# A change to a kernel

A Trainium2 kernel in Tile. Each change is traced through the code before it is run; then its result is given, and at the end why.

## The inputs

From the reference program:

~~~python
D_MODEL = 1024
BATCH = 1
SEQ = 128
DEPTH = 2
DEC_BATCH = 1
DEC_SEQ = 512
PAST_LEN = 128
GRID_W = 64
N_MIXERS = 2
N_A_LAYERS = (DEPTH + 1) // 2
N_B_LAYERS = DEPTH // 2
EXPAND = 2
E_WIDTH = EXPAND * D_MODEL
CHUNK_A = 128
G_A = 8
H_B = 8
D_K = 128
D_V = E_WIDTH // H_B
KW = H_B * D_K
VW = H_B * D_V
CONV_K = 5
CHUNK_B = 64
B_IN_WIDTH = 2 * KW + 2 * VW + 4 * H_B
DEEPNORM_ALPHA = (2.0 * DEPTH) ** 0.25
DEEPNORM_BETA = (8.0 * DEPTH) ** -0.25
LN_EPS = 1e-6
POS_BASE = 10000.0
kernel_name = "hybrid_gmlp_deltanet_diffusion_step"
_first_inputs = setup_inputs
_narrow_inputs = setup_inputs
~~~

The reference program's inputs, by name, type and shape:

~~~text
x_prompt: float32 [1, 128, 1024]
x_sample: float32 [1, 512, 1024]
state_delta: float32 [1, 1, 2, 8, 128, 256]
c: float32 [1, 1024]
c_ctx: float32 [1024]
w_ada: float32 [2, 1024, 3072]
b_ada: float32 [2, 3072]
ln_g: float32 [2, 1024]
ln_b: float32 [2, 1024]
a_w_in: float32 [1, 1024, 6144]
a_ln_g: float32 [1, 2048]
a_ln_b: float32 [1, 2048]
a_w_s: float32 [1, 8, 128, 128]
a_b_s: float32 [1, 8, 128]
a_w_out: float32 [1, 2048, 1024]
b_w_in: float32 [1, 1024, 6176]
b_conv_w: float32 [1, 5, 4096]
b_A_log: float32 [1, 2, 8]
b_dt_bias: float32 [1, 2, 8]
b_norm_g: float32 [1, 256]
b_w_out: float32 [1, 2048, 1024]
~~~

## The kernel

This version passes the check below. Parts that the changes do not touch are left out, as marked.

~~~python
import contextlib
import math
import concourse.bass as bass
import concourse.tile as tile
from concourse import mybir
F32 = mybir.dt.float32
F32R = mybir.dt.float32r
F16 = mybir.dt.float16
AF = mybir.ActivationFunctionType
ALU = mybir.AluOpType
PSUM = bass.MemoryType.PSUM
P = 128
D = 1024
E = 2048
KC = D // P
EC = E // P
NPR = 128
NSA = 512
NT = NPR + NSA
TT = NT // P
HALF = NT // 2
H = 8
DV = 256
CONV = 5
PADN = NT + 2
LN_EPS = 1e-6
ALPHA = (2.0 * 2) ** 0.25
GA = 0.7978845608028654
GB = 0.044715
LV = 7
COUNT = {"pp": 2, "pt": 2, "px": 1, "ps": 3}
WHERE = ("pp", "pp", "pt", "pt", "ps"), ("px", "ps", "ps", "pp", "pp", "pt")
ZLAG = 1
RAWS = 3
HIS = 2
MANUAL = False
NDUM = 1
TUB, U16B, OB, YB, EVLAG = 6, 9, 8, 6, 1
AB = 2
KVB, UQB = 3, 3
SCAN = (0.0, 1.0)
PROMPT = (0, 1)
CONV_AT, CONV_LEN, POST_AT, POST_LEN, NORM_AT, GATE_AT, GATE_STEP = 1.0, 1.0, 2.0, 1.0, 0.0, 2.0, 0.5
ORDER, CAT, CSTEP, CLEN = (0, 1, 2, 3, 4), 0.0, 0.1, 0.6
EXB = 1
TAP0 = 1
EARLY = 2
TAIL, LEFT = 8, 704
TAILA, LOA = 4, (0, 1)
LOB = (1,), (1,)
YLO = (1,)
NFIRST, AHEAD0, XAHEAD, GSQ = 10, 10, 4, 3
GATES = (-1.9, -1.05)
GACT = 0
FILL_LO = (1, 1)
NSPLIT = 4
SPLIT_AT = (1, 1)
def f32(ap):
    return ap.bitcast(F32)
def two(ap):
    return ap.rearrange("p (a b) -> p a b", a=2)
def tok(c):
    s = 0 if c == 0 else 2 + c * P
    return slice(s, s + P)
SLOTS = (("z", -1, 4), ("z", -1, 5), ("head", 2, 0), ("head", 2, 1), ("head", 2, 2), ("head", 2, 3))
PIECES = {"scan": 40, "chunk": 35, "norm_o": 4, "gate_z": 4, "conv": 8, "post_k": 12, "post_q": 6, "post_v": 5, "gates": 32, "residual": 7}
def stages():
    n = len(SLOTS)
    parts = []
    for w in range(-2, H + 1):
        at = lambda d: 0 <= w + d < H
        add = lambda f, arg, t0, t1, k=None: parts.append((f, arg, k or PIECES[f], w + t0, w + t1))
        slots = SLOTS
        if w == H - 2:
            slots = tuple(("z", d, q) for d in (-1, 0, 1) for q in (4, 5))
        elif w > H - 2:
            slots = ()
        for i, (kind, d, q) in enumerate(slots):
            if at(d):
                add("project_" + kind, (w + d, q), i / n, (i + 1) / n, 17)
                if kind == "head":
                    add("conv", (w + d, q), (i + CONV_AT) / n, (i + CONV_AT + CONV_LEN) / n)
                    add(("post_k", "post_q", "post_v", "post_v")[q], (w + d, q), (i + POST_AT) / n,
                        (i + POST_AT + POST_LEN) / n)
        if w == -2:
            add("gates", (), GATES[0] + 2, GATES[1] + 2)
        if w == -1:
            for i in range(TT):
                add("residual", (i,), i / TT, (i + 1) / TT)
        if at(0):
            add("scan", (w,), *SCAN)
        if at(1):
            for i, c in enumerate(ORDER):
                add("chunk", (w + 1, c), CAT + i * CSTEP, CAT + i * CSTEP + CLEN)
        if at(-1):
            add("norm_o", (w - 1,), NORM_AT / n, (NORM_AT + 1) / n)
            for j in range(2):
                add("gate_z", (w - 1, 4 + j), (GATE_AT + GATE_STEP * j) / n, (GATE_AT + 0.5 + GATE_STEP * j) / n)
    return parts
def turns(parts):
    return [i for _, i in sorted((f + (k + 0.5) / n * (t - f), i) for i, (_, _, n, f, t) in enumerate(parts)
                                 for k in range(n))]
class Stream:
    def __init__(self, k, pool, raws, his, lo_engines):
        self.k, self.pool, self.raws, self.his = k, pool, raws, his
        self.lo_engines = lo_engines
        self.items, self.raw, self.parts, self.size, self.at = [], [], [], [], 0
        self.first, self.ahead, self.late = [], raws, {}
        self.split_ahead = his
    def add(self, ap, split=True):
        self.items.append((ap, split))
    def load_to(self, last):
        k, nc = self.k, self.k.nc
        while len(self.raw) < min(last, len(self.items)):
            ap, split = self.items[len(self.raw)]
            size = 1
            for d in ap.shape[1:]:
                size *= d
            if len(self.raw) < len(self.first):
                w = self.first[len(self.raw)]
            else:
                w = k.t(self.pool, [P, D], F32, "wraw", bufs=self.raws)
            dst = w[:, 0:size]
# ... lines 124 to 129 left out
    def split_to(self, last):
        for i in range(max(0, self.at - 1), min(last, len(self.raw))):
            if self.items[i][1] and self.parts[i] is None:
                for _ in self.pieces(i, 1):
                    pass
# ... lines 135 to 142 left out
        self.parts[i] = hl
# ... lines 144 to 149 left out
    def take(self, n=1, lazy=False):
        self.load_to(self.at + self.ahead)
        self.split_to(self.at + (n if lazy else self.split_ahead))
        out = [self.parts[i] or self.raw[i] for i in range(self.at, self.at + n)]
        self.at += n
        return out[0] if n == 1 else out
class Places:
    def __init__(self, **kw):
        self.__dict__.update(kw)
class Trunk:
    def __init__(self, tc, a, o, dbg=None):
        self.tc, self.nc, self.a, self.o = tc, tc.nc, a, o
        self.dbg = dbg
        self.n = 0
    def name(self, s):
        self.n += 1
        return f"{s}_{self.n}"
    def t(self, pool, shape, dt, tag, bufs=None):
        kw = {} if bufs is None else {"bufs": bufs}
        return pool.tile(shape, dt, tag=tag, name=self.name(tag), **kw)
    def pool(self, name, bufs=1, **kw):
        return self.tc.tile_pool(name=name, bufs=bufs, reuse_waits="tile", **kw)
    def dram(self, shape, name):
        return self.tc.dram_tile(shape, F32, name=self.name(name))
    def split(self, hi, lo, src, e_lo=None):
        self.nc.scalar.copy(hi, src)
        (e_lo or self.nc.vector).tensor_tensor(lo, src, f32(hi), op=ALU.subtract)
    def mm3(self, out, l_hi, l_lo, r_hi, r_lo, start, stop):
        mm = self.nc.tensor.matmul
        mm(out, l_hi, r_hi, start=start, stop=False)
        mm(out, l_lo, r_hi, start=False, stop=False)
        mm(out, l_hi, r_lo, start=False, stop=stop)
    def transpose(self, out, src, ident):
        self.nc.tensor.transpose(out, src, ident)
    def rstd(self, sp, var, eps, n=1):
        nc = self.nc
        ve = self.t(sp, [P, n], F32, f"ve{n}")
        nc.vector.tensor_scalar(ve, var, eps, None, op0=ALU.add)
        r = self.t(sp, [P, n], F32, f"rs{n}")
        nc.gpsimd.tensor_tensor(r, ve, self.mhalf[:, 0:n], op=ALU.pow)
        return r
    def gelu2(self, sp, dst, u, n):
        nc = self.nc
        sq = self.t(sp, [P, 512], F32, "gsq", bufs=GSQ)[:, 0:n]
        nc.scalar.activation(sq, u, AF.Square)
        nc.gpsimd.tensor_scalar(sq, sq, GB, 1.0, op0=ALU.mult, op1=ALU.add)
        nc.vector.tensor_tensor(sq, u, sq, op=ALU.mult)
        nc.scalar.activation(sq, sq, AF.Tanh, scale=GA)
        nc.vector.scalar_tensor_tensor(dst, sq, 1.0, u, op0=ALU.add, op1=ALU.mult)
    def constants(self, cp, keep):
        nc, a, t = self.nc, self.a, self.t
        load = nc.sync.dma_start
# ... lines 202 to 224 left out
    def late_constants(self, cp):
        nc, a, t = self.nc, self.a, self.t
        self.ident = t(cp, [P, P], F32, "ident")
        nc.sync.dma_start(self.ident, a["ident"])
        self.gate_d = [self.dram([2, D], "gate") for _ in range(2)]
        self.n1 = [self.dram([P, D], "n1") for _ in range(TT)]
        self.x1 = [self.dram([P, D], "x1") for _ in range(TT)]
    def mod_block(self, sp, pp):
        nc, t = self.nc, self.t
        ps = t(pp, [P, 512], F32, "pmod")
        wa = self.ws.take(2)
        for i in range(2):
            w = wa[i].rearrange("p (k n) -> p k n", k=4)
            for j in range(4):
                nc.tensor.matmul(ps[32 * j : 32 * j + 32, 0:256], self.sil[:, 4 * i + j, :], w[:, j, :],
                                 start=(i == 0), stop=(i == 1), tile_position=(0, 32 * j))
        m = t(sp, [P, 256], F32, "modsb")
        nc.scalar.copy(m, ps[:, 0:256])
        return m
    def mod_shift_scale(self, sp, pp, layer, kc):
        nc = self.nc
        m = self.mod_block(sp, pp)
        pt = self.t(pp, [P, 512], F32, "pmod")
        for s in range(2):
            nc.tensor.matmul(pt[:, 2 * s : 2 * s + 2], m[:, s * P : (s + 1) * P], self.sel2, start=True, stop=True)
        for s in range(2):
            nc.vector.tensor_scalar(self.st[:, layer, kc, s, :], pt[:, 2 * s : 2 * s + 2],
                                    self.b_ada1[:, layer, kc, s : s + 1], None, op0=ALU.add)
    def mod_gate(self, sp, pp, layer, blk):
        nc, t = self.nc, self.t
        m = self.mod_block(sp, pp)
        pg = t(pp, [P, 512], F32, "pmod")
        nc.tensor.matmul(pg[0:2, 0:256], self.sel2, m, start=True, stop=True)
        g = t(sp, [2, 256], F32, "grow")
        cols = slice(blk * 256, (blk + 1) * 256)
        b = t(sp, [2, 256], F32, "gb")
        nc.sync.dma_start(b, self.a["b_adag"][layer : layer + 1, cols].broadcast_to([2, 256]))
        nc.vector.tensor_tensor(g, pg[0:2, 0:256], b, op=ALU.add)
        nc.sync.dma_start(self.gate_d[layer][:, cols], g)
# ... lines 264 to 383 left out
    def out_phase(self, layer, o):
        nc, t = self.nc, self.t
        rt = [t(o.pc, [P, D], F32, f"r{i}") for i in range(TT)]
        gates = [t(o.pc, [P, 2, 512], F32, f"gate{hf}") for hf in range(2)]
# ... lines 388 to 393 left out
        for hf in range(2):
            if layer:
                self.ws.lo_engines = [(nc.gpsimd, nc.vector)[i] for i in LOB[hf]]
            pt = [[(slice(512 // n * j, 512 // n * (j + 1)), o.acc(hf, i + j)) for j in range(n)]
                  for i in range(TT) for n in (1 + hf * (i == TT - 1),)]
            def mms(i, kc, ys, w, part):
                sl = slice(i * P, (i + 1) * P)
                for cols, p in part:
                    self.mm3(p[:, 0 : cols.stop - cols.start], ys[0][:, sl], ys[1][:, sl],
                             w[0][:, kc % 2, cols], w[1][:, kc % 2, cols], kc == 0, kc == EC - 1)
            def done(i, cols, p):
                n = cols.stop - cols.start
                at = hf * 512 + cols.start
                res = rt[i][:, at : at + n]
                tmp = t(o.ps, [P, 512], F32, "otmp", bufs=2)[:, 0:n]
                nc.vector.tensor_tensor(tmp, p[:, 0:n], gates[hf][:, min(i, 1), cols], op=ALU.mult)
                if layer == 0:
                    nc.vector.scalar_tensor_tensor(res, res, ALPHA, tmp, op0=ALU.mult, op1=ALU.add)
                else:
                    (nc.vector if hf else nc.gpsimd).tensor_tensor(res, res, tmp, op=ALU.add)
                if hf:
                    count(i, at, n)
            def count(i, at, n):
                for k in range(at, at + n, 256):
                    nc.vector.bn_stats(stats[:, i, k // 256, :], rt[i][:, k : k + 256])
# ... lines 419 to 448 left out
    def shift(self, sp, mean, r):
        nm = self.t(sp, [P, 1], F32, "onm", bufs=2)
        self.nc.vector.scalar_tensor_tensor(nm, mean, -1.0, r, op0=ALU.mult, op1=ALU.mult)
        return nm
    def load_residual(self, o, layer, i, r):
        nc, a, t = self.nc, self.a, self.t
        if layer == 0:
            nc.sync.dma_start(r, a["x"][i * P : (i + 1) * P, :])
            if i > 0:
                p = t(o.ps, [P, D], F32, "pos", bufs=2)
                nc.sync.dma_start(p, a["pos"][(i - 1) * P : i * P, :])
                nc.gpsimd.tensor_tensor(r, r, p, op=ALU.add)
        else:
            nc.sync.dma_start(r, self.x1[i])
    def ln_rows(self, pool, layer, tag):
        nc, t = self.nc, self.t
        r = t(pool, [P, 2, D], F32, tag)
        nc.sync.dma_start(r, self.a["ln"][layer : layer + 1].broadcast_to([P, 2, D]))
        return r
    def out_a(self, y):
# ... lines 469 to 476 left out
        nc.vector.tensor_tensor(bs, bs, st[:, :, 0, :], op=ALU.add)
        with (self.pool("o_pa", 6, space=PSUM) as ppa, self.pool("o_pt", 2, space=PSUM) as pp,
              self.pool("o_y", 6) as py, self.pool("o_s", 2) as ps, self.pool("o_r", 1) as pc):
            o = Places(pc=pc, ps=ps, tail=TAILA)
            for i in range(1, TAILA // 2 - 1):
                self.ws.late[self.ws.at + EC - i] = lambda: [t(pc, [P, D], F32R, x, bufs=TAILA // 2 - 2)
                                                             for x in ("lhi", "llo")]
            o.acc = lambda hf, i: t(ppa, [P, 512], F32, "pacc")
            def get(hf, kc):
                hi, lo = (t(py, [P, NT], F32R, x) for x in ("yhi", "ylo"))
                self.split(hi, lo, y[:, kc, :])
                return hi, lo
            def finish(i, n, mean, r):
                nm = self.shift(ps, mean, r)
# ... lines 491 to 495 left out
                for q in range(2):
                    pt = t(pp, [P, 4, P], F32, "ptr")
                    ks = slice(4 * q, 4 * q + 4)
                    for j in range(4):
                        kc = 4 * q + j
                        self.transpose(pt[:, j, :], n[:, kc * P : (kc + 1) * P], self.ident)
                    for j in range(4):
                        kc = 4 * q + j
                        scale, bias = gs[:, kc, c : c + 1], bs[:, kc, c : c + 1]
                        if j % 2:
                            nc.vector.tensor_scalar(h[:, kc, :], pt[:, j, :], scale, bias, op0=ALU.mult, op1=ALU.add)
                        else:
                            nc.scalar.activation(h[:, kc, :], pt[:, j, :], AF.Identity, scale=scale, bias=bias)
                    self.split(self.hT_hi[:, ks, sl], self.hT_lo[:, ks, sl], h[:, ks, :], (nc.vector, nc.gpsimd)[LOA[q]])
            o.get, o.finish = get, finish
            self.out_phase(0, o)
    def layer_b(self):
        self.ws.ahead, self.ws.split_ahead = self.ws.raws, self.ws.his
        tc, nc, a, t, pool = self.tc, self.nc, self.a, self.t, self.pool
        self.ws.lo_engines = [nc.gpsimd] * FILL_LO[0] + [nc.vector] * FILL_LO[1]
        self.y_d = [self.dram([P, NT], "yd") for _ in range(EC)]
        self.e_d = self.dram([P, TT, H, P], "ed")
        self.kv_d = [self.dram([P, TT, P + DV], "kvd") for _ in range(H)]
        with contextlib.ExitStack() as banks, pool("b_c") as bc:
            self.banks = {kind: banks.enter_context(pool(f"b_{kind}", n, space=PSUM)) for kind, n in COUNT.items()}
            self.masks = t(bc, [P, 4, P], F32, "masks")
            nc.sync.dma_start(self.masks, a["masks"])
            self.wm = t(bc, [P, LV + 1, 2, P], F16, "wm")
            nc.sync.dma_start(self.wm, a["wm"])
            self.ones = t(bc, [P, 1], F32, "ones")
            nc.vector.memset(self.ones, 1.0)
            self.id16 = t(bc, [P, P], F16, "id16")
            nc.scalar.copy(self.id16, self.ident)
            self.convw = t(bc, [P, H, 4, CONV], F32, "convw")
            nc.sync.dma_start(self.convw, a["convw"])
            self.ngT = t(bc, [P, 2], F32, "ngT")
            nc.sync.dma_start(self.ngT, a["ngT"])
            nc.vector.tensor_scalar(self.ngT, self.ngT, 0.5, None, op0=ALU.mult)
            self.scal = t(bc, [P, 6, TT, H], F32, "scal")
            self.neg = t(bc, [P, 2, TT, H], F32, "neg")
            self.beta = t(bc, [P, TT, 2, H], F32, "beta")
            with pool("b_1", 1) as self.b1, pool("b_2", 2) as self.b2, contextlib.ExitStack() as self.last:
                self.bg = self.last.enter_context(pool("b_g", 1))
                self.lnb = self.ln_rows(self.bg, 0, "lnb0")
                nc.scalar.mul(self.lnb, self.lnb, ALPHA)
                self.xp = [t(self.b1, [P, NT + 6], F32, f"xp{i}") for i in range(2)]
                for x in self.xp:
                    nc.gpsimd.memset(x, 0.0)
                self.nxp = 0
                self.kq, self.ch, self.oo, self.ssq, self.acc, self.zz, self.f = {}, {}, {}, {}, {}, {}, {}
                with (tc.manual_schedule() if MANUAL else contextlib.nullcontext()):
                    parts = stages()
                    gens = [getattr(self, f)(*arg) for f, arg, *_ in parts]
                    count = [0] * len(gens)
                    for i in turns(parts):
                        count[i] += self.step(gens[i], parts[i]) is None
                    for i, g in enumerate(gens):
                        count[i] += sum(1 for _ in g)
                        want = count[i] + 1
                        if parts[i][2] != want:
                            print("PIECES", parts[i], want)
                self.last.close()
                self.out_b()
    def bank(self, kind, shape):
        return self.t(self.banks[kind], shape, F32, kind)
    def step(self, gen, part):
        return next(gen, 1)
    def residual(self, i):
        nc, t = self.nc, self.t
        for k in range(2):
            n = t(self.bg, [P, D // 2], F32, "rn", bufs=3)
            cols = slice(k * D // 2, (k + 1) * D // 2)
            nc.sync.dma_start(n, self.n1[i][:, cols])
            yield
            nc.vector.tensor_tensor(n, n, self.lnb[:, 0, cols], op=ALU.mult)
            yield
            nc.vector.tensor_tensor(n, n, self.lnb[:, 1, cols], op=ALU.add)
            nc.sync.dma_start(self.x1[i][:, cols], n)
            yield
    def gates(self):
        nc, a, t = self.nc, self.a, self.t
        sp = self.bg
# ... lines 578 to 580 left out
        for n in range(2):
            ps = self.bank("pp", [P, 512])
            for kc in range(KC):
                sl = slice(n * HALF, (n + 1) * HALF)
                self.mm3(ps[0:32, 0:HALF], w_hi[:, kc, :], w_lo[:, kc, :], self.hT_hi[:, kc, sl],
                         self.hT_lo[:, kc, sl], kc == 0, kc == KC - 1)
            nc.scalar.copy(abT[:, n * HALF : (n + 1) * HALF], ps[0:32, 0:HALF])
            yield
        pa = self.bank("pt", [P, TT, 2, 2 * H])
        for c in range(TT):
            self.transpose(pa[:, c], abT[:, c * P : (c + 1) * P], self.ident[0:32, 0:32])
        yield
        rows = t(sp, [P, 2, 2 * H], F32, "abrow")
        nc.sync.dma_start(rows, a["arow"].broadcast_to([P, 2, 2 * H]))
        bcast = lambda r: r[:, None, :].broadcast_to([P, TT, 2 * H])
        shape = [P, TT, 2 * H]
        x = t(sp, shape, F32, "gx")
        nc.vector.tensor_tensor(x, pa[:, :, 0, :], bcast(rows[:, 1]), op=ALU.add)
        bt = self.beta.rearrange("p c d h -> p c (d h)")
        nc.scalar.activation(bt, pa[:, :, 1, :], AF.Tanh, scale=0.5)
        nc.vector.tensor_scalar(bt, bt, 0.5, 0.5, op0=ALU.mult, op1=ALU.add)
# ... lines 602 to 608 left out
        nc.vector.tensor_tensor(e, e, d, op=ALU.mult)
        s2 = t(sp, shape, F32, "gs2")
        nc.vector.tensor_tensor(s2, e, e, op=ALU.mult)
        acc = t(sp, shape, F32, "gacc")
        nc.vector.tensor_scalar(acc, s2, 2.0 / 15.0, 2.0 / 13.0, op0=ALU.mult, op1=ALU.add)
        for k in (11, 9, 7, 5, 3, 1):
            nc.vector.tensor_tensor(acc, acc, s2, op=ALU.mult)
            nc.vector.tensor_scalar(acc, acc, 2.0 / k, None, op0=ALU.add)
        nc.vector.tensor_tensor(acc, acc, e, op=ALU.mult)
# ... lines 618 to 629 left out
        for q, (lhs, dr) in enumerate(((m[:, 2], 0), (m[:, 3], 1), (m[:, 0], 0), (m[:, 1], 1), (ones, 0), (ones, 1))):
# ... lines 631 to 677 left out
    def project_head(self, h, q):
        nc = self.nc
        xp = self.xp[self.nxp % 2]
        self.nxp += 1
        self.acc[h, q] = xp
        def evac(n, ps):
            if n == 0:
                nc.scalar.copy(xp[:, 2 : 2 + NPR], ps[:, 0:NPR])
                nc.scalar.copy(xp[:, 4 + NPR : 4 + HALF], ps[:, NPR:HALF])
            else:
                nc.scalar.copy(xp[:, 4 + HALF : 4 + NT], ps[:, 0:HALF])
        yield from self.project(evac)
    def conv(self, h, q):
        nc, t = self.nc, self.t
        xp = self.acc[h, q]
# ... lines 693 to 710 left out
    def gap(self, xp):
        self.nc.gpsimd.memset(xp[:, 2 + NPR : 4 + NPR], 0.0)
    def squares(self, s, xp, dst):
        nc = self.nc
        sq = xp[:, 2 : 2 + PADN]
        nc.scalar.activation(sq, s, AF.Square)
        yield
        for c in range(TT):
            nc.tensor.matmul(dst[:, c : c + 1], sq[:, tok(c)], self.ones, start=True, stop=True)
        self.gap(xp)
        yield
    def sumsq(self, src, dst):
        junk = self.t(self.b1, [P, 256], mybir.dt.bfloat16, "junk")
        n = src.shape[-1]
        self.nc.scalar.activation(junk[:, 0:n], src, AF.Square, accum_out=dst)
    def flip(self, src, c0):
        p = self.bank("px", [P, 4, P])
        n = TT - 1 if c0 else 1
        for c in range(n):
            self.transpose(p[:, c, :], src(c0 + c), self.ident)
        return p[:, 0:n, :]
    def post_k(self, h, q):
        nc, t = self.nc, self.t
        b1, b2 = self.b1, self.b2
        s, xp = self.acc[h, q]
        hi, lo = self.kq[h] = [t(b1, [P, TT, 2, P], F32R, x, bufs=3) for x in ("kqh", "kql")]
        kn = t(b1, [P, TT, P], F32, "nat")
        px = self.bank("px", [P, 4, P])
        yield from self.squares(s, xp, px[:, 1, 0:TT])
        self.transpose(px[:, 0, :], s[:, tok(0)], self.ident)
# ... lines 741 to 743 left out
        yield
        p = self.flip(lambda c: s[:, tok(c)], 1)
        yield
        nc.vector.tensor_tensor(kn[:, 1:TT, :], p, rk[:, 1:TT, None].broadcast_to([P, TT - 1, P]), op=ALU.mult)
        yield
        nc.sync.dma_start(self.kv_d[h][:, :, 0:P], kn)
        for c0 in (1, 0):
            p = self.flip(lambda c: kn[:, c, :], c0)
            yield
            sl = slice(c0, c0 + p.shape[1])
            nc.scalar.copy(hi[:, sl, 0, :], p)
            yield
            nc.vector.tensor_tensor(lo[:, sl, 0, :], p, f32(hi)[:, sl, 0, :], op=ALU.subtract)
            if c0:
                yield
    def post_q(self, h, q):
        nc, t = self.nc, self.t
        s, xp = self.acc[h, q]
        hi, lo = self.kq[h]
        ssq = self.ssq[h] = t(self.b1, [P, TT], F32, "ssq", bufs=5)
        px = self.bank("px", [P, 4, P])
        yield from self.squares(s, xp, px[:, 0, 0:TT])
        nc.vector.tensor_copy(ssq, px[:, 0, 0:TT])
        yield
        s4 = s[:, tok(1).start : tok(4).stop].rearrange("p (c n) -> p c n", c=4)
        self.split(hi[:, 1:TT, 1, :], lo[:, 1:TT, 1, :], s4, nc.gpsimd)
        yield
        self.split(hi[:, 0, 1, :], lo[:, 0, 1, :], s[:, tok(0)], nc.gpsimd)
        yield
    def post_v(self, h, q):
        nc, t = self.nc, self.t
        s, _ = self.acc[h, q]
        v = t(self.b1, [P, TT, P], F32, "nat")
        for c0 in (1, 0):
            p = self.flip(lambda c: s[:, tok(c)], c0)
            yield
            nc.scalar.mul(v[:, c0 : c0 + p.shape[1], :], p, 0.5)
            if c0:
                yield
        nc.sync.dma_start(self.kv_d[h][:, :, P * (q - 1) : P * q], v)
        yield
    def chunk(self, h, c):
        nc, a, t = self.nc, self.a, self.t
        b1, b2 = self.b1, self.b2
        m = self.masks
        hi, lo = self.kq[h]
        half = lambda: self.bank("pt", [P, 2, P])
        tu = lambda: t(b1, [P, 2, 2, P], F16, "TU", bufs=TUB)
        if c == ORDER[0]:
            self.ex = t(b1, [P, TT, P], F32, "ex", bufs=EXB)
            nc.sync.dma_start(self.ex, self.e_d[:, :, h, :])
            self.ch[h] = {}
        ex = self.ex[:, c, :]
        if True:
            pg = half()
            self.mm3(pg, hi[:, c, 0, :], lo[:, c, 0, :], hi[:, c], lo[:, c], True, True)
            yield
            g = t(b1, [P, P], F32, "ge", bufs=AB)
            nc.vector.tensor_tensor(g, pg[:, 0], ex, op=ALU.mult)
            pe = t(b1, [P, P], F32, "pe", bufs=U16B)
            nc.vector.tensor_tensor(pe, pg[:, 1], ex, op=ALU.mult)
            A = t(b1, [P, 2, P], F32, "A", bufs=AB)
            for d in range(2):
                nc.vector.scalar_tensor_tensor(A[:, d], g, self.beta[:, c, d, h : h + 1], m[:, 1 - d],
                                               op0=ALU.mult, op1=ALU.mult)
            A16 = t(b1, [P, 2, P], F16, "A16", bufs=5)
            nc.gpsimd.tensor_tensor(A16, A, self.ident[:, None, :].broadcast_to([P, 2, P]), op=ALU.add)
            L16 = t(b1, [P, 2, P], F16, "L16", bufs=5)
            nc.gpsimd.tensor_tensor(L16, A, A16, op=ALU.subtract)
            yield
            p = half()
            for d in range(2):
                nc.tensor.matmul(p[:, d], A16[:, d], self.id16, start=True, stop=True)
            yield
            x = tu()
            nc.vector.tensor_tensor(x[:, 0], p, self.wm[:, 0], op=ALU.mult)
            nc.gpsimd.tensor_tensor(x[:, 1], A16, self.wm[:, LV], op=ALU.mult)
            T, U = x[:, 0], x[:, 1]
            yield
            for l in range(1, LV):
                last = l == LV - 1
                p = half()
                for d in range(2):
                    nc.tensor.matmul(p[:, d], A16[:, d], T[:, d], start=True, stop=True)
                yield
                y = t(b1, [P, 2, P], F16, "Y", bufs=YB)
                nc.vector.tensor_tensor(y, p, self.wm[:, l], op=ALU.mult)
                yield
                p = self.bank("pt", [P, 2, 2, P])
                for d in range(2):
                    if not last:
                        nc.tensor.matmul(p[:, 0, d], U[:, d], y[:, d], start=True, stop=True)
                    nc.tensor.matmul(p[:, 1, d], y[:, d], U[:, d], start=True, stop=True)
                yield
                if last:
                    U = t(b1, [P, 2, P], F16, "U16", bufs=U16B)
                    nc.scalar.copy(U, p[:, 1])
                else:
                    x = tu()
                    nc.scalar.copy(x, p)
                    T, U = x[:, 0], x[:, 1]
                yield
            p = half()
            for d in range(2):
                nc.tensor.matmul(p[:, d], U[:, d], self.id16, start=True, stop=True)
            yield
            T = t(b1, [P, 2, P], F16, "Y", bufs=YB)
            nc.scalar.copy(T, p)
            yield
            p = half()
            for d in range(2):
                nc.tensor.matmul(p[:, d], A16[:, d], T[:, d], start=True, stop=False)
                nc.tensor.matmul(p[:, d], L16[:, d], T[:, d], start=False, stop=False)
                nc.tensor.matmul(p[:, d], self.id16, T[:, d], start=False, stop=True)
            yield
            r = t(b1, [P, 2, P], F16, "TU", bufs=TUB)
            nc.vector.tensor_tensor(r, self.ident[:, None, :].broadcast_to([P, 2, P]), p, op=ALU.subtract)
            yield
            p = half()
            for d in range(2):
                nc.tensor.matmul(p[:, d], r[:, d], U[:, d], start=True, stop=True)
            yield
            dl = t(b1, [P, 2, P], F16, "D16", bufs=U16B)
            nc.scalar.copy(dl, p)
            self.ch[h][c] = U, dl, pe
            yield
    def scan(self, h):
        nc, a, t = self.nc, self.a, self.t
        if h == 0:
            self.ws.lo_engines = [nc.gpsimd]
            self.last.close()
            self.b0 = self.last.enter_context(self.pool("b_0", 1))
        b1 = self.b0
        (khi, klo), ch = self.kq[h], self.ch[h]
        o = self.oo[h] = [None] * TT
        def own(tag, bufs, n=DV):
            return [t(b1, [P, n], F32R, tag + x, bufs=bufs) for x in ("h", "l")]
        def state(d):
            s = t(b1, [P, DV], F32, "S", bufs=4)
            nc.sync.dma_start(s, a["state"][d, h])
            hl = own("S", 3)
            self.split(*hl, s)
            return s, hl
        def load(c):
            kv = t(b1, [P, P + DV], F32, "kv", bufs=KVB)
            nc.sync.dma_start(kv, self.kv_d[h][:, c, :])
            return kv
        seen = [0] * TT
        def unit(c, d, kv):
            S = nxt[d] if c else None
            parts = own
            U, dl, pe = ch[c]
            more = c == 0 or c != (4 if d == 0 else 1)
            lo_sub = lambda dst, src, hi: nc.vector.tensor_tensor(dst, src, f32(hi), op=ALU.subtract)
            if o[c] is None:
                o[c] = t(b1, [P, DV], F32, "o", bufs=OB)
            ur, dr = parts("u", UQB, P)
            nc.gpsimd.tensor_scalar(ur, U[:, d], 1.0, 0.0, op0=ALU.mult, op1=ALU.add)
            nc.gpsimd.tensor_scalar(dr, dl[:, d], 1.0, 0.0, op0=ALU.mult, op1=ALU.add)
            v = kv[:, P : P + DV]
            rh, rl = parts("r", 3)
            if S is None:
                self.split(rh, rl, v)
            if S is not None:
                s, (sh, sl) = S
                p = self.bank("ps", [P, 2, DV])
                for q in range(2):
                    self.mm3(p[:, q], khi[:, c, q, :], klo[:, c, q, :], sh, sl, True, True)
                yield
                rf = t(b1, [P, DV], F32, "rf", bufs=2)
                nc.vector.scalar_tensor_tensor(rf, p[:, 0], self.neg[:, d, c, h : h + 1], v, op0=ALU.mult, op1=ALU.add)
                yield
                nc.scalar.copy(rh, rf)
                yield
                lo_sub(rl, rf, rh)
                eg = self.scal[:, d, c, h : h + 1]
                if not seen[c]:
                    nc.scalar.activation(o[c], p[:, 1], AF.Copy, scale=eg)
                else:
                    nc.vector.scalar_tensor_tensor(o[c], p[:, 1], eg, o[c], op0=ALU.mult, op1=ALU.add)
            qf = t(b1, [P, P], F32, "qf")
            nc.gpsimd.tensor_tensor(qf, pe, self.masks[:, 2 + d], op=ALU.mult)
            qhi, qlo = parts("q", UQB, P)
            nc.gpsimd.tensor_scalar(qhi, qf, 1.0, 0.0, op0=ALU.mult, op1=ALU.add)
            nc.gpsimd.tensor_tensor(qlo, qf, f32(qhi), op=ALU.subtract)
            yield
            p = self.bank("ps", [P, 2, DV])
            self.mm3(p[:, 0], ur, dr, rh, rl, True, True)
            if more:
                kh, kl = parts("kd", UQB, P)
                sc = self.scal[:, 2 + d, c, h : h + 1]
                nc.scalar.activation(kh, kv[:, 0:P], AF.Copy, scale=sc)
                nc.vector.scalar_tensor_tensor(kl, kv[:, 0:P], sc, f32(kh), op0=ALU.mult, op1=ALU.subtract)
            yield
            vh, vl = parts("vn", 3)
            beta = self.beta[:, c, d, h : h + 1]
            nc.scalar.activation(vh, p[:, 0], AF.Copy, scale=beta)
            yield
            nc.vector.scalar_tensor_tensor(vl, p[:, 0], beta, f32(vh), op0=ALU.mult, op1=ALU.subtract)
            yield
            p2 = None
            if more:
                p2 = p[:, 0]
                self.mm3(p2, kh, kl, vh, vl, True, True)
            self.mm3(p[:, 1], qhi, qlo, vh, vl, True, True)
            yield
            if p2 is not None:
                s2 = t(b1, [P, DV], F32, "S", bufs=4)
                if S is None:
                    nc.scalar.copy(s2, p2)
                    nc.sync.dma_start(self.o["new_state"][d, h], s2)
                else:
                    nc.vector.scalar_tensor_tensor(s2, S[0], self.scal[:, 4 + d, c, h : h + 1], p2,
                                                   op0=ALU.mult, op1=ALU.add)
            if c == 0 and d == 0:
                nc.scalar.copy(o[c], p[:, 1])
            else:
                nc.vector.tensor_tensor(o[c], o[c], p[:, 1], op=ALU.add)
            seen[c] += 1
            yield
            if more and S is not None:
                hl = parts("S", 3)
                nc.scalar.copy(hl[0], s2)
                yield
                lo_sub(hl[1], s2, hl[0])
                nxt[d] = (s2, hl)
        def together(*live):
            live = list(live)
            while live:
                for g in list(live):
                    if next(g, 0) == 0:
                        live.remove(g)
                if live:
                    yield
        nxt = [state(0), state(1)]
        prompt = load(0)
        for s in range(4):
            units = [unit(1 + s, 0, load(1 + s)), unit(4 - s, 1, load(4 - s))]
            if s in PROMPT:
                units.append(unit(0, PROMPT.index(s), prompt))
            yield from together(*units)
    def norm_o(self, h):
        nc, t = self.nc, self.t
        b2 = self.b2
        o, ssq = self.oo[h], self.ssq[h]
        sso = t(b2, [P, TT], F32, "sso")
        for c in range(TT):
            self.sumsq(o[c], sso[:, c : c + 1])
        yield
        qe = t(b2, [P, TT], F32, "qe")
        e = float(P) * LN_EPS
        nc.vector.tensor_scalar(qe, ssq, e, e * 4.0 * LN_EPS, op0=ALU.mult, op1=ALU.add)
        nc.vector.scalar_tensor_tensor(qe, sso, 1.0 / DV, qe, op0=ALU.mult, op1=ALU.add)
        f = self.rstd(b2, qe, 0.0, TT)
        yield
        for c in range(TT):
            nc.gpsimd.tensor_scalar(o[c], o[c], f[:, c : c + 1], 0.0, op0=ALU.mult, op1=ALU.add)
        yield
    def project_z(self, h, q):
        nc = self.nc
        if h == H - 2:
            z2 = self.t(self.b1, [P, NT + 6], F32, f"xp{q - 4}")[:, 0:NT]
        else:
            z2 = self.t(self.b1, [P, NT], F32, "z2", bufs=2)
        self.zz[h, q] = z2
        def evac(n, ps):
            dst = z2[:, n * HALF : (n + 1) * HALF]
            nc.scalar.activation(dst, ps[:, 0:HALF], AF.Tanh, scale=0.5)
            nc.vector.scalar_tensor_tensor(dst, dst, 1.0, ps[:, 0:HALF], op0=ALU.add, op1=ALU.mult)
        yield from self.project(evac)
    def gate_z(self, h, q):
        nc, t = self.nc, self.t
        z2, o = self.zz[h, q], self.oo[h]
        j = q - 4
        for c0 in (1, 0):
            p = self.flip(lambda c: o[c][:, j * P : (j + 1) * P], c0)
            yield
            sl = slice(c0 * P, (c0 + p.shape[1]) * P)
            nc.vector.scalar_tensor_tensor(z2[:, sl], p.rearrange("p c n -> p (c n)"), self.ngT[:, j : j + 1],
                                           z2[:, sl], op0=ALU.mult, op1=ALU.mult)
        nc.sync.dma_start(self.y_d[2 * h + j], z2)
        yield
    def out_b(self):
        nc, a, t = self.nc, self.a, self.t
        with self.pool("ob_c") as pc:
            o = Places(pc=pc, ps=pc, tail=TAIL)
            place = lambda: [t(self.b1, [P, TT, 2, P], F32R, x, bufs=3).rearrange("p c k n -> p (c k n)")
                             for x in ("kqh", "kql")]
            for i in range(1, TAIL // 2 - 1):
                self.ws.late[len(self.ws.items) - i] = place
            ln1 = self.ln_rows(pc, 1, "ln1")
            pair, resident = [None], []
            def acc(hf, i):
                return self.bank(WHERE[hf][i], [P, 512])
            def get(hf, kc):
                if kc >= KC and hf == 1:
                    return [x[:, kc - KC, :] for x in resident]
                if kc == KC:
                    resident[:] = [t(self.ph, [P, KC, NT], F32R, x) for x in ("hThi", "hTlo")]
                if kc < KC and kc % 2 == 0:
                    pair[:] = [t(self.b1, [P, TT, 2, P], F32R, x, bufs=3).rearrange("p c k n -> p (c k n)")
                               for x in ("kqh", "kql")]
                if kc < KC:
                    hi, lo = (x[:, kc % 2 * NT : (kc % 2 + 1) * NT] for x in pair)
                else:
                    hi, lo = (x[:, kc - KC, :] for x in resident)
                y = t(self.b2, [P, PADN], F32, "cacc")[:, 0:NT]
                nc.sync.dma_start(y, self.y_d[kc])
                self.split(hi, lo, y, (nc.gpsimd, nc.vector)[YLO[kc % len(YLO)]])
                return hi, lo
# ... lines 1054 to 1070 left out
        def ada(layer, blk):
            for i in range(2):
                s.add(a["w_ada"][layer, blk, i], split=False)
# ... lines 1074 to 1111 left out
def trunk(tc, a, o, dbg=None):
    Trunk(tc, a, o, dbg).run()
def sincos(pos, dim):
    import numpy as np
    n = np.float32
    omega = n(1.0) / (n(10000.0) ** (np.arange(dim // 2, dtype=n) / n(dim // 2)))
    ang = pos.astype(n)[:, None] * omega.astype(n)[None, :]
    return np.concatenate([np.sin(ang), np.cos(ang)], axis=-1).astype(n)
def layout(i):
    import numpy as np
    c_ = np.ascontiguousarray
    a = {}
    x = np.concatenate([i["x_prompt"][0], i["x_sample"][0]], axis=0)
    a["x"] = c_(x)
    a["xT"] = c_(x.T.reshape(KC, P, NT))
    er, ec = sincos(np.arange(8), 512), sincos(np.arange(64), 512)
    a["posr"] = c_(er.T.reshape(4, P, 8).transpose(1, 0, 2))
    a["posc"] = c_(ec.T.reshape(4, P, 64).transpose(1, 0, 2))
    a["pos"] = c_(np.concatenate([np.repeat(er, 64, axis=0), np.tile(ec, (8, 1))], axis=1))
    cc = np.stack([i["c_ctx"], i["c"][0]], axis=0)
    a["cT"] = c_(cc.T.reshape(KC, P, 2).transpose(1, 0, 2))
    r = np.arange(P)
    a["sel2"] = c_((r[:, None] % 32 == np.arange(2)[None, :]).astype(np.float32))
    w = i["w_ada"].reshape(2, KC, P, 3 * D)
    ss = w[..., : 2 * D].reshape(2, KC, P, 2, KC, P).transpose(0, 4, 2, 1, 3, 5).reshape(2, KC, P, KC, 256)
    gt = w[..., 2 * D :].reshape(2, KC, P, 4, 256).transpose(0, 3, 2, 1, 4)
    w = np.concatenate([ss, gt], axis=1)
    a["w_ada"] = c_(w.reshape(2, KC + 4, P, 2, 4, 256).transpose(0, 1, 3, 2, 4, 5))
    a["b_adaT"] = c_(i["b_ada"][:, : 2 * D].reshape(2, 2, KC, P).transpose(3, 0, 2, 1))
    a["b_adag"] = c_(i["b_ada"][:, 2 * D :])
    w = i["a_w_in"][0].reshape(KC, P, 3, E)
    a["w_v"] = c_(w[:, :, 1, :].reshape(KC, P, 4, 512).transpose(2, 1, 0, 3))
    a["w_uz"] = c_(w[:, :, 0::2, :].reshape(KC, P, 2, EC, P).transpose(3, 2, 1, 0, 4))
    a["wsT"] = c_(i["a_w_s"][0].transpose(2, 0, 1))
    a["a_gT"] = c_(i["a_ln_g"][0].reshape(EC, P).T)
    a["a_b"] = c_(i["a_ln_b"])
    a["a_bs"] = c_(i["a_b_s"][0].reshape(1, 8 * P))
    for n, s in (("a_wo", "a_w_out"), ("b_wo", "b_w_out")):
        a[n] = c_(i[s][0].reshape(EC, P, 2, 512).transpose(2, 1, 0, 3))
    ln = np.stack([i["ln_g"], i["ln_b"]], axis=1)
    a["ln"] = c_(ln)
    a["lnT"] = c_(ln[0].reshape(2, KC, P).transpose(2, 0, 1))
    w = i["b_w_in"][0].reshape(KC, P, 6176)
    q, k = (w[:, :, s : s + D].reshape(KC, P, H, 1, P) for s in (0, D))
    v, z = (w[:, :, s : s + E].reshape(KC, P, H, 2, P) for s in (2 * D, 2 * D + E))
    a["w_b"] = c_(np.concatenate([k, q, v, z], axis=3).transpose(2, 3, 1, 0, 4))
    a["w_ab"] = c_(w[:, :, 6144:].transpose(1, 0, 2))
    w = i["b_conv_w"][0]
    q, k = (w[:, s : s + D].reshape(CONV, H, 1, P) for s in (0, D))
    v = w[:, 2 * D :].reshape(CONV, H, 2, P)
    a["convw"] = c_(np.concatenate([k, q, v], axis=2).transpose(3, 1, 2, 0))
    a["arow"] = c_(np.stack([i["b_A_log"][0].reshape(16), i["b_dt_bias"][0].reshape(16)])[None])
    a["ngT"] = c_(i["b_norm_g"][0].reshape(2, P).T)
    a["state"] = c_(i["state_delta"][0, 0])
    p, f = r[:, None], r[None, :]
    a["ident"] = c_((p == f).astype(np.float32))
    a["masks"] = c_(np.stack([p > f, p < f, p <= f, p >= f], axis=1).astype(np.float32))
    wm = []
    for l in range(LV):
        b = 1 << l
        low = (p // (2 * b) == f // (2 * b)) & (p // b % 2 == 1) & (f // b % 2 == 0)
        m = (p == f).astype(np.float16) - low.astype(np.float16)
        wm.append(np.stack([m, m.T], axis=1))
    wm.append(wm[0][:, ::-1])
    a["wm"] = c_(np.stack(wm, axis=1))
    return a
_OUTS = [("y_prompt", (NPR, D)), ("y_sample", (NSA, D)), ("new_state", (2, H, P, DV))]
def kernel(**inputs):
    import numpy as np
    import concourse.bacc as bacc
    from concourse.bass_utils import run_bass_kernel_spmd
    nc = bacc.Bacc("TRN2", target_bir_lowering=False, num_devices=1)
    arrays, a, o = {}, {}, {}
    for name, v in layout({k: np.asarray(v) for k, v in inputs.items()}).items():
        arrays[f"in_{name}"] = v
        a[name] = nc.dram_tensor(f"in_{name}", v.shape, mybir.dt.from_np(v.dtype), kind="ExternalInput").ap()
    for name, shape in _OUTS:
        o[name] = nc.dram_tensor(f"out_{name}", shape, F32, kind="ExternalOutput").ap()
    with tile.TileContext(nc) as tc:
        trunk(tc, a, o)
    r = run_bass_kernel_spmd(nc, [arrays], core_ids=[0]).results[0]
    return (r["out_y_prompt"].reshape(1, NPR, D), r["out_y_sample"].reshape(1, NSA, D),
            r["out_new_state"].reshape(1, 1, 2, H, P, DV))
~~~

## The check

Each version is built for the chip and then run in the instruction-level simulator with its race detector on. The run must end, and the outputs must be finite and agree with the reference within bounds. A version can fail by a data race, a semaphore race, a deadlock, NaN or inf, wrong values, a read of memory that it has not written, or a refusal by the build. The simulator fills memory that was never written with NaN and refuses most reads of bytes that still belong to an earlier tile. Tile gives a tile its slot at its first write; tiles of one tag take their slots in the order in which the code first writes them, while other ready work may be reordered; a deadlock over slots is found when the kernel is built.

## Change 1, to the kernel above

~~~diff
--- before.py
+++ after.py
@@ -34,12 +34,14 @@
 RAWS = 3
 HIS = 2
 MANUAL = False
+PRIO = {}
 NDUM = 1
 TUB, U16B, OB, YB, EVLAG = 6, 9, 8, 6, 1
 AB = 2
 KVB, UQB = 3, 3
-SCAN = (0.0, 1.0)
-PROMPT = (0, 1)
+SCAN = (0.0, 0.8)
+STEPS = ((0, 0), (0, 1)), ((1, 0), (4, 1)), ((2, 0), (3, 1)), ((3, 0), (2, 1)), ((4, 0), (1, 1))
+RB, SB = 2, 3
 CONV_AT, CONV_LEN, POST_AT, POST_LEN, NORM_AT, GATE_AT, GATE_STEP = 1.0, 1.0, 2.0, 1.0, 0.0, 2.0, 0.5
 ORDER, CAT, CSTEP, CLEN = (0, 1, 2, 3, 4), 0.0, 0.1, 0.6
 EXB = 1
@@ -63,7 +65,7 @@
     s = 0 if c == 0 else 2 + c * P
     return slice(s, s + P)
 SLOTS = (("z", -1, 4), ("z", -1, 5), ("head", 2, 0), ("head", 2, 1), ("head", 2, 2), ("head", 2, 3))
-PIECES = {"scan": 40, "chunk": 35, "norm_o": 4, "gate_z": 4, "conv": 8, "post_k": 12, "post_q": 6, "post_v": 5, "gates": 32, "residual": 7}
+PIECES = {"scan": 46, "chunk": 35, "norm_o": 4, "gate_z": 4, "conv": 8, "post_k": 12, "post_q": 6, "post_v": 5, "gates": 32, "residual": 7}
 def stages():
     n = len(SLOTS)
     parts = []
@@ -520,7 +522,7 @@
             self.banks = {kind: banks.enter_context(pool(f"b_{kind}", n, space=PSUM)) for kind, n in COUNT.items()}
             self.masks = t(bc, [P, 4, P], F32, "masks")
             nc.sync.dma_start(self.masks, a["masks"])
-            self.wm = t(bc, [P, LV + 1, 2, P], F16, "wm")
+            self.wm = t(bc, [P, LV + 1, P], F16, "wm")
             nc.sync.dma_start(self.wm, a["wm"])
             self.ones = t(bc, [P, 1], F32, "ones")
             nc.vector.memset(self.ones, 1.0)
@@ -559,7 +561,9 @@
     def bank(self, kind, shape):
         return self.t(self.banks[kind], shape, F32, kind)
     def step(self, gen, part):
-        return next(gen, 1)
+        off = PRIO.get(part[0], 0)
+        with (self.tc.high_priority(off) if off else contextlib.nullcontext()):
+            return next(gen, 1)
     def residual(self, i):
         nc, t = self.nc, self.t
         for k in range(2):
@@ -788,7 +792,6 @@
         m = self.masks
         hi, lo = self.kq[h]
         half = lambda: self.bank("pt", [P, 2, P])
-        tu = lambda: t(b1, [P, 2, 2, P], F16, "TU", bufs=TUB)
         if c == ORDER[0]:
             self.ex = t(b1, [P, TT, P], F32, "ex", bufs=EXB)
             nc.sync.dma_start(self.ex, self.e_d[:, :, h, :])
@@ -804,50 +807,59 @@
             nc.vector.tensor_tensor(pe, pg[:, 1], ex, op=ALU.mult)
             A = t(b1, [P, 2, P], F32, "A", bufs=AB)
             for d in range(2):
-                nc.vector.scalar_tensor_tensor(A[:, d], g, self.beta[:, c, d, h : h + 1], m[:, 1 - d],
+                nc.vector.scalar_tensor_tensor(A[:, 1 - d], g, self.beta[:, c, d, h : h + 1], m[:, 1 - d],
                                                op0=ALU.mult, op1=ALU.mult)
             A16 = t(b1, [P, 2, P], F16, "A16", bufs=5)
             nc.gpsimd.tensor_tensor(A16, A, self.ident[:, None, :].broadcast_to([P, 2, P]), op=ALU.add)
             L16 = t(b1, [P, 2, P], F16, "L16", bufs=5)
             nc.gpsimd.tensor_tensor(L16, A, A16, op=ALU.subtract)
             yield
+            x = t(b1, [P, 640], F16, "TU", bufs=TUB)
+            full = x[:, 0 : 4 * P].rearrange("p (s k n) -> p s k n", s=2, k=2)
             p = half()
             for d in range(2):
-                nc.tensor.matmul(p[:, d], A16[:, d], self.id16, start=True, stop=True)
-            yield
-            x = tu()
-            nc.vector.tensor_tensor(x[:, 0], p, self.wm[:, 0], op=ALU.mult)
-            nc.gpsimd.tensor_tensor(x[:, 1], A16, self.wm[:, LV], op=ALU.mult)
-            T, U = x[:, 0], x[:, 1]
+                nc.tensor.matmul(p[:, d], A16[:, 1 - d], self.id16, start=True, stop=True)
+            yield
+            nc.vector.tensor_tensor(full[:, :, 0], p, self.wm[:, 0:2], op=ALU.mult)
+            nc.gpsimd.tensor_tensor(full[:, :, 1], A16, self.wm[:, 0:2], op=ALU.mult)
+            U = full[:, :, 1]
             yield
             for l in range(1, LV):
+                b = 1 << l
+                n = P // (2 * b)
                 last = l == LV - 1
+                cols = lambda d: full[:, d, 0].rearrange("p (j k b) -> p j k b", k=2, b=b)[:, :, d]
                 p = half()
                 for d in range(2):
-                    nc.tensor.matmul(p[:, d], A16[:, d], T[:, d], start=True, stop=True)
+                    nc.tensor.matmul(p[:, 0, d * 64 : d * 64 + 64], A16[:, 1 - d], cols(d), start=True, stop=True)
                 yield
-                y = t(b1, [P, 2, P], F16, "Y", bufs=YB)
-                nc.vector.tensor_tensor(y, p, self.wm[:, l], op=ALU.mult)
+                y = t(b1, [P, P], F16, "Y", bufs=YB)
+                yc = y.rearrange("p (j k b) -> p k j b", k=2, b=b)
+                pair = lambda ap: ap.rearrange("p (k j b) -> p k j b", k=2, b=b)
+                nc.vector.tensor_tensor(yc, pair(p[:, 0]), pair(self.wm[:, l + 1]), op=ALU.mult)
                 yield
-                p = self.bank("pt", [P, 2, 2, P])
+                part = x[:, 0 : 4 * P + 2 * b].rearrange("p (s n) -> p s n", s=2)[:, :, 0 : 2 * P]
+                part = part.rearrange("p s (j k b) -> p s j k b", k=2, b=b)[:, :, :, 0]
+                p = half()
                 for d in range(2):
                     if not last:
-                        nc.tensor.matmul(p[:, 0, d], U[:, d], y[:, d], start=True, stop=True)
-                    nc.tensor.matmul(p[:, 1, d], y[:, d], U[:, d], start=True, stop=True)
+                        nc.tensor.matmul(p[:, d, 0:64], full[:, 1 - d, 1], yc[:, d], start=True, stop=True)
+                    nc.tensor.matmul(p[:, d, 64:P], y, part[:, d, n:], start=True, stop=True)
                 yield
                 if last:
                     U = t(b1, [P, 2, P], F16, "U16", bufs=U16B)
-                    nc.scalar.copy(U, p[:, 1])
+                    quarter = lambda ap: ap.rearrange("p (q n) -> p q n", n=64)
+                    Uq = quarter(U.rearrange("p s n -> p (s n)"))
+                    nc.scalar.copy(Uq[:, 0:4:3], p[:, :, 64:P])
+                    nc.gpsimd.tensor_scalar(Uq[:, 1:3], quarter(x)[:, 3:7:3], 1.0, 0.0, op0=ALU.mult, op1=ALU.add)
                 else:
-                    x = tu()
-                    nc.scalar.copy(x, p)
-                    T, U = x[:, 0], x[:, 1]
+                    nc.scalar.copy(part, p.rearrange("p s (j b) -> p s j b", b=b))
                 yield
             p = half()
             for d in range(2):
                 nc.tensor.matmul(p[:, d], U[:, d], self.id16, start=True, stop=True)
             yield
-            T = t(b1, [P, 2, P], F16, "Y", bufs=YB)
+            T = t(b1, [P, 2, P], F16, "T16", bufs=YB)
             nc.scalar.copy(T, p)
             yield
             p = half()
@@ -856,7 +868,7 @@
                 nc.tensor.matmul(p[:, d], L16[:, d], T[:, d], start=False, stop=False)
                 nc.tensor.matmul(p[:, d], self.id16, T[:, d], start=False, stop=True)
             yield
-            r = t(b1, [P, 2, P], F16, "TU", bufs=TUB)
+            r = t(b1, [P, 2, P], F16, "R16", bufs=YB)
             nc.vector.tensor_tensor(r, self.ident[:, None, :].broadcast_to([P, 2, P]), p, op=ALU.subtract)
             yield
             p = half()
@@ -879,7 +891,7 @@
         def own(tag, bufs, n=DV):
             return [t(b1, [P, n], F32R, tag + x, bufs=bufs) for x in ("h", "l")]
         def state(d):
-            s = t(b1, [P, DV], F32, "S", bufs=4)
+            s = t(b1, [P, DV], F32, "S", bufs=SB)
             nc.sync.dma_start(s, a["state"][d, h])
             hl = own("S", 3)
             self.split(*hl, s)
@@ -898,10 +910,10 @@
             if o[c] is None:
                 o[c] = t(b1, [P, DV], F32, "o", bufs=OB)
             ur, dr = parts("u", UQB, P)
-            nc.gpsimd.tensor_scalar(ur, U[:, d], 1.0, 0.0, op0=ALU.mult, op1=ALU.add)
-            nc.gpsimd.tensor_scalar(dr, dl[:, d], 1.0, 0.0, op0=ALU.mult, op1=ALU.add)
+            nc.gpsimd.tensor_scalar(ur, U[:, 1 - d], 1.0, 0.0, op0=ALU.mult, op1=ALU.add)
+            nc.gpsimd.tensor_scalar(dr, dl[:, 1 - d], 1.0, 0.0, op0=ALU.mult, op1=ALU.add)
             v = kv[:, P : P + DV]
-            rh, rl = parts("r", 3)
+            rh, rl = parts("r", RB)
             if S is None:
                 self.split(rh, rl, v)
             if S is not None:
@@ -935,7 +947,7 @@
                 nc.scalar.activation(kh, kv[:, 0:P], AF.Copy, scale=sc)
                 nc.vector.scalar_tensor_tensor(kl, kv[:, 0:P], sc, f32(kh), op0=ALU.mult, op1=ALU.subtract)
             yield
-            vh, vl = parts("vn", 3)
+            vh, vl = parts("vn", RB)
             beta = self.beta[:, c, d, h : h + 1]
             nc.scalar.activation(vh, p[:, 0], AF.Copy, scale=beta)
             yield
@@ -948,7 +960,7 @@
             self.mm3(p[:, 1], qhi, qlo, vh, vl, True, True)
             yield
             if p2 is not None:
-                s2 = t(b1, [P, DV], F32, "S", bufs=4)
+                s2 = t(b1, [P, DV], F32, "S", bufs=SB)
                 if S is None:
                     nc.scalar.copy(s2, p2)
                     nc.sync.dma_start(self.o["new_state"][d, h], s2)
@@ -976,11 +988,14 @@
                 if live:
                     yield
         nxt = [state(0), state(1)]
-        prompt = load(0)
-        for s in range(4):
-            units = [unit(1 + s, 0, load(1 + s)), unit(4 - s, 1, load(4 - s))]
-            if s in PROMPT:
-                units.append(unit(0, PROMPT.index(s), prompt))
+        prompt = None
+        for step in STEPS:
+            units = []
+            for c, d in step:
+                kv = load(c) if c else prompt or load(c)
+                if c == 0:
+                    prompt = kv
+                units.append(unit(c, d, kv))
             yield from together(*units)
     def norm_o(self, h):
         nc, t = self.nc, self.t
@@ -1166,14 +1181,15 @@
     p, f = r[:, None], r[None, :]
     a["ident"] = c_((p == f).astype(np.float32))
     a["masks"] = c_(np.stack([p > f, p < f, p <= f, p >= f], axis=1).astype(np.float32))
-    wm = []
-    for l in range(LV):
+    odd = lambda x, b: x // b % 2
+    join = lambda b, m, n: ((m == n) * 1 - ((m // (2 * b) == n // (2 * b)) & (odd(m, b) != odd(n, b)))).astype(np.float16)
+    m = join(1, p, f)
+    wm = [np.where(p >= f, m, 0), np.where(p <= f, m, 0)]
+    for l in range(1, LV):
         b = 1 << l
-        low = (p // (2 * b) == f // (2 * b)) & (p // b % 2 == 1) & (f // b % 2 == 0)
-        m = (p == f).astype(np.float16) - low.astype(np.float16)
-        wm.append(np.stack([m, m.T], axis=1))
-    wm.append(wm[0][:, ::-1])
-    a["wm"] = c_(np.stack(wm, axis=1))
+        cols = np.argsort(odd(r, b), kind="stable")
+        wm.append(join(b, p, f)[:, cols])
+    a["wm"] = c_(np.stack(wm, axis=1).astype(np.float16))
     return a
 _OUTS = [("y_prompt", (NPR, D)), ("y_sample", (NSA, D)), ("new_state", (2, H, P, DV))]
 def kernel(**inputs):
~~~

### Trace

1. Hunks in order.
- Constants: `PRIO = {}`, `SCAN` to 0.8, `STEPS` replaces `PROMPT`, `RB, SB = 2, 3`; `PIECES["scan"]` 40 to 46.
- `wm` tile goes from [P,8,2,P] to [P,8,P] F16. `step` may enter `high_priority`.
- `chunk`: `A` is written at index `1 - d`; one `TU` tile of 640 F16 holds T and U of both triangles and is updated in place; each level works on half the columns; `Y` becomes [P,P]; new tags `T16` and `R16`; PSUM stays tag `pt`.
- `scan`: `S` bufs 3, `r` and `vn` bufs 2, `U[:, 1 - d]` and `dl[:, 1 - d]`, prompt units run first.
- `layout`: `wm` is rebuilt.

2. Do host `wm` and tile agree? The list holds 2 masks plus levels 1 to 6, 8 in all, stacked on axis 1: [128,8,128] float16. The tile is `[P, LV + 1, P]` = [128,8,128]. The level index `l + 1` runs 2 to 7. Agreed.

3. Orientation. d=0 writes `A[:, 1]` with `m[:, 1]` (p<f, upper); d=1 writes `A[:, 0]`, lower. `p[:, d]` is the transpose of `A16[:, 1 - d]`: lower for d=0, upper for d=1. Masks `wm[:, 0:2]` are lower, then upper. Hence `full[:, 0]` holds two lower matrices (T0 from A16[1] transposed, U0 from A16[0]) and `full[:, 1]` two upper ones. Both products have shape [P,2,P]. T0 is the transpose of U1, and T1 that of U0.

4. Level 1: b=2, n=32. `cols(0)` takes T0's even blocks, `cols(1)` T1's odd blocks, 64 columns each. `A16[:, 1 - d]` is the right factor, since T0 inverts A16[1] transposed. PSUM `p[:, 0]` holds 64 even, then 64 odd columns. Does the mask share that order? The stable argsort of `odd(r, b)` puts even blocks first, and `pair` splits both as k, j, b. `yc` puts the blocks back at natural columns. The 64+64 columns fill all of `y`. The order holds.

5. T update: `matmul(p[:, d, 0:64], full[:, 1 - d, 1], yc[:, d])`. For d=0 this is U1 transposed, i.e. T0, times the even columns of Y: the block update for a lower inverse, whose odd columns do not change. For d=1 it mirrors.

6. U update uses all of `y` as stationary, mixing both triangles. Does the foreign half spoil it? For d=0, U0's even columns have nonzeros only in even rows, since U0 is block diagonal at size b. Even rows of y transposed are the identity plus entries at odd columns, which meet zeros. Odd rows come from Y1 and give the wanted cross block. The diagonal in `y` is 1 from unit triangles. The mixture is harmless, for d=1 too.

7. `part` addressing. `x[:, 0:512+2b]` in two gives s stride 256+b. s=0 selects even blocks from 0; s=1 starts at 256+b and selects odd blocks. Level 1: starts 0 and 258. Level 3, b=8: s=1 starts at 264, and its last block is 504..511. Level 6, b=64: s=0 takes 0:64 and 128:192, s=1 takes 320:384 and 448:512; the view needs 640 columns, exactly the tile. Columns 512 to 639 are never written; does anything read them? Index 0 on k drops the one block reaching beyond 512, and `quarter(x)[:, 3:7:3]` stops at 448. No unwritten byte is read.

8. Copy back: `p` as "s (j b)" has 2n blocks, T's n then U's n, matching `part`. It overwrites `x` after the matmuls that read it; Tile tracks that write-after-read and the next level's read-after-write. The four matmuls of one bank use disjoint columns, each with start and stop, so the cleared written bits of the PSUM page in the Trainium skill cost nothing. On the last level only 64:P is written, and only `p[:, :, 64:P]` is read.

9. Last level: Uq quarters 0 and 3 take new U0 even and U1 odd columns. Quarters 1 and 2 come from x quarters 3 (192:256, U0 odd) and 6 (384:448, U1 even). All four quarters are written before the transposes. The correction keeps index d throughout `A16`, `L16`, `T`, `U`; scan's `1 - d` restores the direction for both U and dl.

10. Operands: in `chunk`'s changed lines GpSimd touches only `x`, `A16`, `wm` and `U`, all SBUF. Apart from the `A` line, ScalarE and VectorE read PSUM and write F16 to SBUF. VectorE takes one PSUM tensor. Patterns have at most three free dims. Matmul outputs [P,64] against moving [P,n,b] carry equal counts; the Trainium skill does not say whether the builder wants equal ranks, a small residue.

11. Scan pieces: the prompt step yields 6 times, three chained steps 10 each, the last 9: 45, plus 1 is 46, the new constant. `load(c) if c else prompt or load(c)` loads once for c=0, then reuses the tile.

12. `S` with 3 slots: states 0 and 1 stay live through step 0. Prompt d=0 takes the third; prompt d=1 needs another while both states are held. Does it block? `dma_start(self.o["new_state"][d, h], s2)` is the only reader of the first and waits on nothing later, so its slot returns to the free pool. Step 1, d=0 takes the slot freed by prompt d=1; the write of `s2` ends the old state's life, so d=1 reuses that. Later steps hold two plus one in transit. This relies on any free slot being taken, which is how Tile allocates.

13. `r` and `vn` with 2: each step has exactly two units, and the mm3 readers precede the next step's writes. `S` h/l with 3: two states, then a third; the first's matmuls are already done. `kv`: 0, 1, 4 fill three; 2 and 3 wait for finished units. `ps`: the fourth bank use follows the first's reads by `rf` and `o[c]`. No cycle.

14. `o` has 8 slots. The previous head holds 5, and c=0, 1, 4 take three. c=2 is first written after 6+10+3 yields, about 19.5/46*0.8 = 0.34 of the window. Before, it was 13.5/40 = 0.34. gate_z reads the previous head's tiles around 0.33 to 0.5 and needs only `px`, `z2` and those tiles, none held by the blocked write, so it can be scheduled ahead.

15. `U16`, `D16` and `pe` with 9: the tenth tile, chunk 4 of the next head, needs one release. c=0 is now fully consumed in step 0, earlier than before. `TU` is taken once per chunk, so nothing holds one while wanting another; `T16` and `R16` are short-lived.

16. Space: TU +1536 B, Y -1536, T16 and R16 +6144, wm -2048; b_0 loses 2048+2048+1024. During scan the net is -1024 B. With `b_g` or `ob_c` in place of `b_0` it is +4096 B; those totals include omitted lines (gates, out_phase, out_b) and cannot be formed.

17. Priority: `PRIO.get` returns 0, so `nullcontext` is used. In `layout`, `(m == n) * 1` avoids boolean subtraction.

18. Weighing: no fault found. The riskiest new access is the staggered `part` view; `[:, :, :, 0]` with the 640-wide tile closes it. What remains is the 4 KiB growth beside `ob_c` and builder shape rules. The forecast is a pass.

Verdict before the run: it passes the check (chance of passing: 84 in 100).

### Result

The version passed the check.

## Why change 1 passed

A near version deadlocked:

~~~text
DeadlockException: Deadlock detected!
Tile ul_1466_7833 (needed by I-7835, InstTensorScalarPtr from kernel.py::914) is waiting for a slot of tag 'ul' of pool 'b_0' (bufs=3); all of that tag's slots are held by ul_1420_7683, ul_1425_7696, ul_1459_7819.
Tile uh_1465_7832 (needed by I-7834, InstTensorScalarPtr from kernel.py::913) is waiting for a slot of tag 'uh' of pool 'b_0' (bufs=3); all of that tag's slots are held by uh_1419_7682, uh_1424_7695, uh_1458_7818.
Tile qf_1552_8154 (needed by I-8155, InstTensorTensor from kernel.py::937) is waiting for a slot of tag 'qf' of pool 'b_0' (bufs=1); all of that tag's slots are held by qf_1469_7840.
[cut]
~~~

From that version to this one:

~~~diff
--- before.py
+++ after.py
@@ -40,5 +40,5 @@
 AB = 2
 KVB, UQB = 3, 3
-SCAN = (0.0, 1.0)
+SCAN = (0.0, 0.8)
 STEPS = ((0, 0), (0, 1)), ((1, 0), (4, 1)), ((2, 0), (3, 1)), ((3, 0), (2, 1)), ((4, 0), (1, 1))
 RB, SB = 2, 3
@@ -66,5 +66,5 @@
     return slice(s, s + P)
 SLOTS = (("z", -1, 4), ("z", -1, 5), ("head", 2, 0), ("head", 2, 1), ("head", 2, 2), ("head", 2, 3))
-PIECES = {"scan": 40, "chunk": 35, "norm_o": 4, "gate_z": 4, "conv": 8, "post_k": 12, "post_q": 6, "post_v": 5, "gates": 32, "residual": 7}
+PIECES = {"scan": 46, "chunk": 35, "norm_o": 4, "gate_z": 4, "conv": 8, "post_k": 12, "post_q": 6, "post_v": 5, "gates": 32, "residual": 7}
 def stages():
     n = len(SLOTS)
@@ -849,8 +849,8 @@
                 if last:
                     U = t(b1, [P, 2, P], F16, "U16", bufs=U16B)
-                    for d in range(2):
-                        nc.scalar.copy(U[:, d, d * 64 : d * 64 + 64], p[:, d, 64:P])
-                        nc.gpsimd.tensor_scalar(U[:, d, 64 - d * 64 : P - d * 64], full[:, d, 1, 64 - d * 64 : P - d * 64],
-                                                1.0, 0.0, op0=ALU.mult, op1=ALU.add)
+                    quarter = lambda ap: ap.rearrange("p (q n) -> p q n", n=64)
+                    Uq = quarter(U.rearrange("p s n -> p (s n)"))
+                    nc.scalar.copy(Uq[:, 0:4:3], p[:, :, 64:P])
+                    nc.gpsimd.tensor_scalar(Uq[:, 1:3], quarter(x)[:, 3:7:3], 1.0, 0.0, op0=ALU.mult, op1=ALU.add)
                 else:
                     nc.scalar.copy(part, p.rearrange("p s (j b) -> p s j b", b=b))
~~~

The easiest break is the piece count. `turns` gives each `scan` generator only as many turns as `PIECES` says. What remains runs in `count[i] += sum(1 for _ in g)`, after every head's turns. The new `STEPS` yield 6 + 3*10 + 9 = 45 times, so `scan` needs 46 pieces, and `"scan": 46` supplies them.

The near version kept 40. Each scan then stops at the fourth yield of its last step. Both units there have written `ur`, `dr`, `rh` and `rl`, but `self.mm3(p[:, 0], ur, dr, rh, rl, True, True)` is not yet emitted. Two of the three `uh`/`ul` slots and both `r` slots (`RB` is 2) wait for readers traced at the very end.

The next head's first prompt unit takes the third `uh`/`ul` slot and gets no `r` slot. The second finds none, which fits `ul_1466_7833` waiting on three holders. That `ul_1420_7683` and `ul_1425_7696` are the stopped pair is likely; the message does not name heads, and the `r` wait is not printed.

The rule comes from the message: a tile waits while its tag's slots are held. The leftover order comes from the code. The near version is a build deadlock, so no program existed; 46 pieces with `SCAN` at 1.0 is not run.

On a chip. No chip run of this version is shown, and a pass in the simulator leaves that open.

The trace in hindsight. The forecast was right. Step 11 decided it: 6 + 30 + 9 = 45, plus 1 is 46. It did not state what a lower count would do, namely leave the last pieces behind all heads. The sums of step 16 recount: +4096 B shared and -5120 B in `b_0`. Step 14 guessed that `gate_z` can be scheduled ahead, and step 12 leaned on slot allocation; the pass settles both for this build. It also settles the equal-rank doubt of step 10 and the space doubt of step 16.

To carry over. When a change alters how often a generator yields and a table fixes its turns, recount the yields: leftover pieces traced after later work can hold slots that the later work needs.
